# A change to a kernel

A Trainium2 kernel in Tile. Each change is traced through the code before it is run; then its result is given, and at the end why.

## The inputs

From the reference program:

~~~python
D_MODEL = 1024
BATCH = 1
SEQ = 512
DEPTH = 1
CHUNK = 64
N_MEM = 256
EPS = 1e-6
NEG_INF = -1e30
N_NORMS = 6
BRANCH_DIM = D_MODEL // 2
N_BRANCH = 3
HEAD_DIM = 64
A_Q_HEADS = BRANCH_DIM // HEAD_DIM
A_KV_HEADS = 2
A_GROUP = A_Q_HEADS // A_KV_HEADS
A_Q_DIM = A_Q_HEADS * HEAD_DIM
A_KV_DIM = A_KV_HEADS * HEAD_DIM
WINDOW = 128
WINDOW_CHUNKS = WINDOW // CHUNK
ATT_BLOCK = 128
SGU_CHUNK = 128
SGU_GROUPS = 4
SGU_DIM = BRANCH_DIM
SGU_GROUP_DIM = SGU_DIM // SGU_GROUPS
POOL_WINDOWS = (2, 4, 8, 16)
POOL_GROUPS = 4
POOL_DIM = BRANCH_DIM
POOL_GROUP_DIM = POOL_DIM // POOL_GROUPS
IN_SIZES = (A_Q_DIM, A_KV_DIM, A_KV_DIM, SGU_DIM, SGU_DIM, POOL_DIM, N_BRANCH * D_MODEL)
IN_DIM = A_Q_DIM + 2 * A_KV_DIM + 2 * SGU_DIM + POOL_DIM + N_BRANCH * D_MODEL
MEM_HEADS = 4
MEM_HEAD_DIM = 128
MEM_DIM = MEM_HEADS * MEM_HEAD_DIM
D_FF = 4 * D_MODEL
kernel_name = "hybrid_gated_parallel_streaming_trunk"
_drawn_inputs = setup_inputs
def setup_inputs(seed: int = 0) -> dict:
    key = jax.random.key(seed)
    ks = jax.random.split(key, 20)
    f32 = jnp.float32
    def dense(k, shape, fan_in):
        return jax.random.normal(k, shape, f32) * (fan_in ** -0.5)
    return {
        "x": jax.random.normal(ks[0], (BATCH, SEQ, D_MODEL), f32),
        "mem": jax.random.normal(ks[1], (BATCH, N_MEM, D_MODEL), f32),
        "g_norm": 1.0 + 0.1 * jax.random.normal(ks[2], (DEPTH, N_NORMS, D_MODEL), f32),
        "g_mem": 1.0 + 0.1 * jax.random.normal(ks[3], (DEPTH, D_MODEL), f32),
        "w_in": dense(ks[4], (DEPTH, D_MODEL, IN_DIM), D_MODEL),
        "attn_sinks": 0.5 * jax.random.normal(ks[5], (DEPTH, A_Q_HEADS), f32),
        "w_spatial": dense(ks[6], (DEPTH, SGU_GROUPS, SGU_CHUNK, SGU_CHUNK), SGU_CHUNK),
        "b_spatial": 1.0 + 0.1 * jax.random.normal(ks[7], (DEPTH, SGU_GROUPS, SGU_CHUNK), f32),
        "g_sgu": 1.0 + 0.1 * jax.random.normal(ks[8], (DEPTH, SGU_DIM), f32),
        "w_pool": dense(ks[9], (DEPTH, POOL_GROUPS, POOL_GROUP_DIM, POOL_GROUP_DIM), POOL_GROUP_DIM),
        "pool_scale": 1.0 + 0.1 * jax.random.normal(ks[10], (DEPTH, POOL_DIM), f32),
        "w_branch": dense(ks[11], (DEPTH, N_BRANCH, BRANCH_DIM, D_MODEL), BRANCH_DIM),
        "w_out": dense(ks[12], (DEPTH, D_MODEL, D_MODEL), D_MODEL),
        "w_q_mem": dense(ks[13], (DEPTH, D_MODEL, MEM_DIM), D_MODEL),
        "w_kv_mem": dense(ks[14], (DEPTH, D_MODEL, 2 * MEM_DIM), D_MODEL),
        "w_o_mem": dense(ks[15], (DEPTH, MEM_DIM, D_MODEL), MEM_DIM),
        "w_up": dense(ks[16], (DEPTH, D_MODEL, D_FF), D_MODEL),
        "w_down": dense(ks[17], (DEPTH, D_FF, D_MODEL), D_FF),
    }
def setup_inputs(seed=0):
    import zlib
    import numpy as np
    out = dict(_drawn_inputs(seed))
    spreads = {}
    factors = {'attn_sinks': 23.983}
    for name, (base, spread) in spreads.items():
        noise = np.random.default_rng([zlib.crc32(name.encode()), seed]).standard_normal(out[name].shape)
        drawn = base * np.exp(spread * noise) if base else spread * noise
        out[name] = __import__('jax').numpy.asarray(drawn.astype(out[name].dtype))
    for name, factor in factors.items():
        out[name] = (out[name] * factor).astype(out[name].dtype)
    return out
~~~

## The kernel

This version passes the check below. Parts that the changes do not touch are left out, as marked.

~~~python
import math
from contextlib import ExitStack
import numpy as np
import concourse.bass as bass
import concourse.tile as tile
from concourse import mybir
from concourse._compat import with_exitstack
F32 = mybir.dt.float32
F32R = mybir.dt.float32r
AF = mybir.ActivationFunctionType
ALU = mybir.AluOpType
AX = mybir.AxisListType
P = 128
D = 1024
S = 512
NT = S // P
KD = D // P
HALF = 256
M = 256
EPS = 1e-6
NEG = -8e30
NSLOT, NHALF, NBIG = 29, 9, 8
NRING, NMORE = 6, 2
WARM = 10
LAG = 2
FILL0 = 2
AHEAD = 4
UPK, UP0 = 4, 5
NPAIR = (2, 4, 4, 4)
FIRST = (0, 4, 12, 20, 28)
T_Q = 0
T_K = T_Q + 4
T_V = T_K + 1
T_SV = T_V + 1
T_SU = T_SV + 4
T_PC = T_SU + 4
T_GATE = T_PC + 4
T_BR = T_GATE + 24
T_OUT = T_BR + 12
T_QM = T_OUT + 8
T_KM = T_QM + 4
T_VM = T_KM + 4
T_OM = T_VM + 4
T_UP = T_OM + 4
T_DN = T_UP + 32
START = (T_K, T_V, T_Q)
N_W = T_DN + 32
C_ID, C_MA, C_M0, C_RC = 0, 128, 384, 640
C_N = 672
V_G, V_GM, V_PS = 0, 48, 56
V_N = 60
@with_exitstack
def trunk(ctx: ExitStack, tc: tile.TileContext, xT, xt0, memT, wst, cst, vec, rows, wsp, wpl, out):
    nc = tc.nc
    tn = ctx.enter_context(tc.tile_pool(name="tn", bufs=1))
    per = ctx.enter_context(tc.tile_pool(name="per", bufs=1))
    wp = ctx.enter_context(tc.tile_pool(name="wp", bufs=1))
    sl = ctx.enter_context(tc.tile_pool(name="sl", bufs=1))
    pp = ctx.enter_context(tc.tile_pool(name="pp", bufs=8, space=bass.MemoryType.PSUM))
    cs = per.tile([P, C_N], F32, name="cs")
    vc = per.tile([P, 64], F32, name="vc")[:, :V_N]
    ident = cs[:, C_ID:C_ID + P]
    ones = tn.tile([P, 1], F32, name="ones")
    mhalf = tn.tile([P, 4], F32, name="mhalf")
    def slot(name, dt=F32, shape=None):
        return sl.tile(shape or [P, S], dt, name=name, tag="slot", bufs=NSLOT)
    late = []
    def half(name):
        return late[0].tile([P, HALF], F32, name=name, tag="half", bufs=NHALF)
    def tiny(name, bufs=3):
        return tn.tile([P, 4], F32, name=name, tag=name, bufs=bufs)
    def pair(name, shape=None):
        return slot(name + "h", F32R, shape), slot(name + "l", F32R, shape)
    def pair_of(pool, name):
        return tuple(pool.tile([P, S], F32R, name=name + z, tag="act", bufs=2 * KD) for z in "hl")
    def bank(name="ps"):
        return pp.tile([P, 512], F32, name=name, tag="ps")
    keep = tc.keep_in_program_order
    def mm(*args, **kw):
        keep(nc.tensor.matmul(*args, **kw))
    def turn(o, i):
        keep(nc.tensor.transpose(o, i, ident))
    wdma = {}
    nparts = [0]
    def parts_of(name, shape=None):
        nparts[0] += 1
        pool, n = (late[0], NMORE) if late and nparts[0] % 4 == 0 else (wp, NRING)
        return tuple(pool.tile(shape or [P, 1024], F32R, name=f"w{c}{name}", tag=f"w{c}", bufs=n) for c in ("hi", "lo"))
    def wraw(i):
        return wp.tile([P, 1024], F32, name=f"wraw{i}", tag="wraw", bufs=2)
    def wtiles(i):
        return wraw(i), *parts_of(i)
    def wtile(i, fence=()):
        raw, hi, lo = wtiles(i)
        wdma[i] = nc.sync.dma_start(raw, wst[i]).ins
        with ExitStack() as c:
            for ins in fence:
                c.enter_context(tc.issue_after(ins))
            split(hi, lo, raw)
        return hi, lo
    def after(i, dst, src):
        with tc.issue_after(wdma[i]):
            nc.sync.dma_start(dst, src)
    def free(ins):
        return ins
    def split(hi, lo, src, order=free):
        return (order(nc.scalar.copy(hi, src)).ins,
                order(nc.vector.tensor_tensor(lo, src, hi.bitcast(F32), op=ALU.subtract)).ins)
    def split_scaled(hi, lo, src, g, order=free):
        order(nc.scalar.activation(hi, src, AF.Identity, scale=g))
        order(nc.vector.scalar_tensor_tensor(lo, src, g, hi.bitcast(F32), op0=ALU.mult, op1=ALU.subtract))
    def mm3(o, a, b, first, last):
        mm(o, lhsT=a[0], rhs=b[0], start=first, stop=False)
        mm(o, lhsT=a[0], rhs=b[1], start=False, stop=False)
        mm(o, lhsT=a[1], rhs=b[0], start=False, stop=last)
    def blk(w, j, n=P):
        return tuple(z[:, j * n:(j + 1) * n] for z in w)
    def cut(act, lo, hi):
        return tuple(z[:, lo:hi] for z in act)
    def halfcut(hf):
        return hf * HALF, (hf + 1) * HALF
    def gemm(w, act, j0, nk, ps, lo=0, hi=S):
        for k in range(nk):
            mm3(ps, blk(w, j0 + k), cut(act[k], lo, hi), k == 0, k == nk - 1)
    def sqacc(sacc, src, first, n, eng=None, order=free):
        if first:
            order(nc.scalar.activation(sacc, src, AF.Square))
        else:
            sq = half("sq") if n == HALF else slot("sq")
            order(nc.scalar.activation(sq, src, AF.Square))
            order((eng or nc.vector).tensor_tensor(sacc, sacc, sq, op=ALU.add))
    class Rstd:
        def __init__(self, sacc, n, dim=D):
            self.t = n // P
            ps = bank()
            for i in range(self.t):
                mm(ps[:, i:i + 1], lhsT=sacc[:, i * P:(i + 1) * P], rhs=ones, start=True, stop=True)
            ms, self.rs = tiny("ms"), tiny("rs", 4)
            nc.vector.tensor_scalar(ms[:, :self.t], ps[:, :self.t], 1.0 / dim, EPS, op0=ALU.mult, op1=ALU.add)
            nc.gpsimd.tensor_tensor(self.rs[:, :self.t], ms[:, :self.t], mhalf[:, :self.t], op=ALU.pow)
        def spread(self):
            ps = bank()
            for i in range(self.t):
                mm(ps[:, i * P:(i + 1) * P], lhsT=self.rs[:, i:i + 1].broadcast_to([P, P]), rhs=ident,
                   start=True, stop=True)
            return ps[:, :self.t * P]
        def copied(self):
            n = self.t * P
            t = half("rb") if n == HALF else slot("rb")
            self.end = nc.vector.tensor_copy(t, self.spread()).ins
            return t
    with ExitStack() as c1:
        a = c1.enter_context(tc.tile_pool(name="a", bufs=1))
        def whole(name, dt=F32, shape=None):
            return a.tile(shape or [P, 4, HALF], dt, name=name, tag="s", bufs=8)
        rows2 = [a.tile([P, 2, S], F32, name=f"xr{i}", tag="wq", bufs=4) for i in range(4)]
        prob = {0: whole("s0")}
        warm, ps = slot("warm"), bank()
        nc.vector.memset(warm[:, :P], 0.0)
        nc.vector.memset(ones, 1.0)
        nc.vector.memset(mhalf, -0.5)
        for _ in range(WARM):
# ... lines 163 to 165 left out
        sink = tn.tile([P, 8], F32, name="sink")
# ... lines 167 to 187 left out
        for k in range(KD):
            if k == 3:
                split(*raw[2][1:], raw[2][0], keep)
            sqacc(sacc, x0[k], k == 0, S, order=keep)
        def block(i, w=None, fence=()):
            ps = bank()
            gemm(w or wtile(i, fence), xg, 0, KD, ps)
            return ps
        def scaled(ps, name):
            t = slot(name)
            nc.vector.tensor_tensor(t, ps, rb0, op=ALU.mult)
            return t
# ... lines 200 to 208 left out
        def slot1(name, dt=F32, shape=None):
            return a.tile(shape or [P, S], dt, name=name, tag="slot1", bufs=4)
# ... lines 211 to 219 left out
        def quad(name, dt=F32R):
            return a.tile([P, 4, S], dt, name=name, tag="y", bufs=4)
        yah, yal = quad("yah"), quad("yal")
        nsink = tn.tile([P, 8], F32, name="nsink")
# ... lines 224 to 228 left out
        def products(n):
            ks = max(n - 1, 0) * P
            ps = {(h, bp): bank() for bp in range(2) for h in range(2)}
            for b in range(4):
                for x, y, z in ((0, 0, 0), (0, 1, 1), (1, 0, 2)):
                    for h in range(2):
                        r = slice(h * 64, (h + 1) * 64)
                        mm(ps[h, b // 2][:, b % 2 * 256:(b % 2 + 1) * 256], lhsT=q[b][x][r, n * P:(n + 1) * P],
                           rhs=kk[y][r, ks:ks + 256], start=z == 0, stop=z == 2)
            for h in range(2):
                raws[2 * n + h] = [ps[h, bp] for bp in range(2)]
# ... lines 240 to 258 left out
        def normalised(i):
            es, den, rd = stats[i]
            nc.vector.tensor_tensor(den, den, es, op=ALU.add)
            nc.vector.reciprocal(rd, den)
            for b in range(4):
                z = prob[i][:, b, :]
                nc.scalar.activation(z, z, AF.Identity, scale=rd[:, b:b + 1])
        def turned(i):
            n, h = units[i]
            ptr[i] = tuple(whole(f"t{i}{z}", F32R, [P, 2, S]) for z in "hl")
            for kb in range(2 if n else 1):
                pt = bank()
                for b in range(4):
                    turn(pt[:, b * P:(b + 1) * P], prob[i][:, b, kb * P:(kb + 1) * P])
                ends[i] = split(*(z[:, kb, :] for z in ptr[i]), pt)
        def mixed(i):
            n, h = units[i]
            r = slice(h * 64, (h + 1) * 64)
            ks = max(n - 1, 0)
            po = bank()
            nb = 2 if n else 1
            for kb in range(nb):
                mm3(po, (vh[:, ks + kb, :], vl[:, ks + kb, :]), tuple(z[:, kb, :] for z in ptr[i]), kb == 0, kb == nb - 1)
            po4 = po[r].rearrange("p (b i) -> p b i", b=4)
            split(yah[r, :, n * P:(n + 1) * P], yal[r, :, n * P:(n + 1) * P], po4)
        def fence(j):
            i = j - FILL0 - AHEAD
            if i >= 0:
                return exps[min(i, len(exps) - 1)], maxed[min(i, len(exps) - 1)]
            return qend if j > 1 else (r0.end,)
        ssv = tn.tile([P, NT], F32, name="ssv")
        vn, wsv = [], []
        def vgate(t):
            if not wsv:
                wsv.extend(wtile(T_SV + i, fence(8 + i)) for i in range(4))
            ps = bank()
            for k in range(KD):
                mm3(ps, cut(xg[k], t * P, (t + 1) * P), blk(wsv[k // 2], k % 2, 512), k == 0, k == KD - 1)
            vn.append(ps)
        def vgelu(t):
            gv = slot1(f"gv{t}")
            nc.scalar.activation(gv, vn[t], AF.Gelu_apprx_tanh, scale=r0.rs[:, t:t + 1])
            nc.scalar.activation(slot("sq"), gv, AF.Square, accum_out=ssv[:, t:t + 1])
            vn[t] = gv
        c, u = quad("c", F32), quad("u", F32)
        def into(z, g, i, j):
            nc.vector.tensor_tensor(z[:, g, :], block(i, None, fence(j)), rb0, op=ALU.mult)
# ... lines 306 to 359 left out
        nc.gpsimd.tensor_tensor(rsv, msv, mhalf, op=ALU.pow)
        def sub(o, p, q):
            nc.vector.tensor_tensor(o, p, q, op=ALU.subtract)
        def add(o, p, q):
            nc.vector.tensor_tensor(o, p, q, op=ALU.add)
        def mul(o, p, q):
            nc.vector.tensor_tensor(o, p, q, op=ALU.mult)
        def each(y):
            return [tuple(z[:, b, :] for z in y) for b in range(4)]
        ys = {0: each((yah, yal))}
        ncr = tn.tile([P, NT], F32, name="nrs")
        nc.vector.tensor_scalar_mul(ncr, r0.rs, -1.0)
        xs = {i: tuple(whole(f"x{i}{z}", F32R) for z in "hl") for i in (5, 7, 6, 3)}
        def quarters(j):
            lo, hi = rows2[j], rows2[2 + j]
            with tc.issue_after(exps[-1]):
                for i in range(2):
                    for r, k in ((lo, 2 * j + i), (hi, 4 + 2 * j + i)):
                        nc.scalar.activation(r[:, i, :], r[:, i, :], AF.Identity, scale=vc[:, V_G + k:V_G + k + 1])
            a0, a1, b0, b1 = lo[:, :, :HALF], lo[:, :, HALF:], hi[:, :, :HALF], hi[:, :, HALF:]
            def cast(i, src, sign=None):
                h, l = (z[:, 2 * j:2 * j + 2, :] for z in xs[i])
                if sign:
                    split_scaled(h, l, src, sign)
                else:
                    split(h, l, src)
            sub(b1, b1, a1)
            cast(5, b1)
            sub(a1, a0, a1)
            cast(7, a1)
            add(a0, a0, b1)
            cast(6, a0, -1.0)
            sub(b0, a0, b0)
            cast(3, b0)
        def block_of(i, j, tb):
            t = slice(tb * P, (tb + 1) * P)
            if i in xs:
                return tuple(z[:, j, t] for z in xs[i])
            hf, k = {1: (0, j), 2: (0, 4 + j), 4: (1, 4 + j)}[i]
            return tuple(z[:, hf * HALF + tb * P:hf * HALF + (tb + 1) * P] for z in xg[k])
        wq, sg, acc, pss = {}, {}, {}, {}
        def quarter(n, ab, of="wq"):
            got = []
            for pp in range(2):
                t = (a.tile([P, 1024], F32, name=f"wq{ab}", tag="wq", bufs=4) if of == "wq" else wraw(f"q{ab}"))
                nc.sync.dma_start(t, wst[T_GATE + 8 * n + 2 * ab + pp])
                got.append(t)
            return got
        def gathered(n):
            wq[0], wq[1] = quarter(n, 0), quarter(n, 1)
        def plus(q, n, ab):
            for pp in range(2):
                nc.gpsimd.dma_start(q[pp], wst[T_GATE + 8 * n + 2 * ab + pp], accum_op=ALU.add)
# ... lines 413 to 442 left out
        GROUP = {1: "y", 6: "y", 7: "y", 4: "y", 5: "z", 3: "z", 2: "x"}
        AT = {1: (0, 0), 2: (0, 0), 6: (0, 1), 3: (0, 1), 7: (1, 1), 4: (1, 0)}
        def gproduct(n, i, ws):
            for tb in range(2):
                g = GROUP[i]
# ... lines 448 to 470 left out
                if i in (2, 3, 4, 7):
                    nc.scalar.activation(z, ps if i == 4 else z, AF.Sigmoid, scale=(ncr if cc else r0.rs)[:, t:t + 1])
                    if n == 0:
                        mul(acc[t, cc], acc[t, cc], z)
        def bunit(n, cc, t, ws):
            ps = bank()
            for b in range(4):
                mm3(ps, cut(ys[n][b], t * P, (t + 1) * P), cut(ws[b // 2], b % 2 * 512, b % 2 * 512 + 512), b == 0, b == 3)
            if n == 0:
                acc[t, cc] = slot(f"acc{t}{cc}")
                nc.scalar.copy(acc[t, cc], ps)
            else:
                z = sg[t, cc]
                mul(z, z, ps)
                add(acc[t, cc], acc[t, cc], z)
        def bready(n, cc):
            return [wtile(T_BR + 4 * n + 2 * cc + p) for p in range(2)]
        def spatial():
            yb = quad("ybh"), quad("ybl")
            ys[1] = each(yb)
            for g in range(4):
                ps = bank()
                for n in range(NT):
                    mm(ps[:, n * P:(n + 1) * P], lhsT=vn[n][:, g * P:(g + 1) * P], rhs=wsT[:, g, :], start=True, stop=True)
                t = slot(f"sp{g}")
                nc.vector.tensor_tensor(t.rearrange("p (n i) -> p n i", n=NT), ps.rearrange("p (n i) -> p n i", n=NT),
                                        bsp[:, g:g + 1, :].broadcast_to([P, NT, P]), op=ALU.add)
                mul(t, t, u[:, g, :])
                split(*ys[1][g], t)
        def pooled():
            ps = [bank() for _ in range(4)]
            for g in range(4):
                mm(ps[g], lhsT=wpool[:, g, :], rhs=c[:, g, :], start=True, stop=True)
            yc = quad("ych"), quad("ycl")
            ys[2] = each(yc)
            for g in range(4):
                split_scaled(*ys[2][g], ps[g], vc[:, V_PS + g:V_PS + g + 1])
        mg = []
        def merged(hf):
            if not mg:
                mg.extend(pair(f"mg{k}") for k in range(KD))
# ... lines 512 to 524 left out
        G = [1, 5, 2, 6, 7, 4, 3]
        steps = [("B", 0, 0), ("B", 0, 1), ("S",), ("P",)] + [("G", 0, i) for i in G] + [("G", 1, i) for i in G] + [
            ("B", 1, 0), ("B", 1, 1)] + [("G", 2, i) for i in G] + [("E", 0), ("E", 1)]
        got = {}
        def prepare(st):
            if st == ("B", 0, 1):
                quarters(0)
                for t in range(NT):
                    nc.vector.scalar_tensor_tensor(vn[t], vn[t], rsv[:, t:t + 1], gsg, op0=ALU.mult, op1=ALU.mult)
            if st == ("S",):
                quarters(1)
                gathered(0)
            if st[0] == "B":
                return bready(*st[1:])
            if st[0] == "G":
                return gready(*st[1:])
            if st[0] == "E":
                return bready(2, st[1])
        for n in range(-2, len(steps)):
            if n + 2 < len(steps):
                got[n + 2] = prepare(steps[n + 2])
            if n < 0:
                continue
            st = steps[n]
            if st[0] == "B":
                for t in range(NT):
                    bunit(*st[1:], t, got[n])
            if st[0] == "S":
                spatial()
            if st[0] == "P":
                pooled()
            if st[0] == "G":
                gproduct(*st[1:], got[n])
        e = got[len(steps) - 2], got[len(steps) - 1]
        for t in range(NT):
            for cc in range(2):
# ... lines 561 to 563 left out
    late.append(ctx.enter_context(tc.tile_pool(name="late", bufs=1)))
    x, xend = {}, {}
    def gvec(i, k):
        return vc[:, V_G + i * KD + k:V_G + i * KD + k + 1]
    def rstd(ss, name):
        ms, rs = tiny("ms")[:, 0:1], tiny(name, NT)[:, 0:1]
        nc.vector.scalar_tensor_tensor(ms, ss[:, 0:1], EPS, ss[:, 1:2], op0=ALU.add, op1=ALU.add)
        nc.gpsimd.tensor_tensor(rs, ms, mhalf[:, 0:1], op=ALU.pow)
        return rs
    def squares(ss, c, src):
        nc.scalar.activation(slot("sq"), src, AF.Square, scale=1.0 / 32, accum_out=ss[:, c:c + 1])
    def residual(t, ss, yg):
        rs = rstd(ss, "ry")
        for c in range(2):
            xend[t] = nc.vector.scalar_tensor_tensor(x[t][c], yg[c], rs, x[t][c], op0=ALU.mult, op1=ALU.add).ins
    def factor(t):
        ss = tiny("sx")
        for c in range(2):
            squares(ss, c, x[t][c])
        return rstd(ss, "rx")
    def by_channel(hf, dst, gi):
        for k in range(0, KD, 2):
            pt = bank()
            for j in range(2):
                for tb in range(2):
                    turn(pt[:, j * HALF + tb * P:j * HALF + (tb + 1) * P],
                         x[2 * hf + tb][k // 4][:, (k % 4 + j) * P:(k % 4 + j + 1) * P])
            for j in range(2):
                nc.scalar.activation(cut(dst[k + j], *halfcut(hf))[0], pt[:, j * HALF:(j + 1) * HALF], AF.Identity,
                                     scale=gvec(gi, k + j))
            for j in range(2):
                hi, lo = cut(dst[k + j], *halfcut(hf))
                nc.vector.scalar_tensor_tensor(lo, pt[:, j * HALF:(j + 1) * HALF], gvec(gi, k + j), hi.bitcast(F32),
                                               op0=ALU.mult, op1=ALU.subtract)
    with ExitStack() as c2:
        m = c2.enter_context(tc.tile_pool(name="m", bufs=1))
        def big(name, dt=F32, shape=None):
            return m.tile(shape or [P, 4, HALF], dt, name=name, tag="big", bufs=NBIG)
        ssm = half("ssm")
        mh = [(big(f"mh{i}", F32R), big(f"ml{i}", F32R)) for i in range(2)]
        mx = [tuple(z[:, k % 4, :] for z in mh[k // 4]) for k in range(KD)]
        mt = {}
        def fetched(k):
            mt[k] = half(f"mt{k}")
            nc.gpsimd.dma_start(mt[k], memT[k * P:(k + 1) * P, :])
        def memory(k):
            if k + 4 < KD:
                fetched(k + 4)
            split_scaled(*mx[k], mt[k], vc[:, V_GM + k:V_GM + k + 1])
            sqacc(ssm, mt[k], k == 0, M, nc.gpsimd)
        for k in range(4):
            fetched(k)
        def grow(name, at):
            g = big(name, F32, [P, 1024])
            nc.gpsimd.dma_start(g, rows[0:1, at:at + 1024].broadcast_to([P, 1024]))
            return g
# ... lines 620 to 622 left out
        def projected(c, t):
            ps = bank()
            for k in range(KD):
                mm3(ps, cut(mg[k], t * P, (t + 1) * P), blk(wout[c, k // 2], k % 2, 512), k == 0, k == KD - 1)
            if c == 0:
                sss[t] = tiny("sy", NT)
            squares(sss[t], c, ps)
            ygs[t, c] = slot("yg") if c else yg0[t // 2][:, t % 2, :]
            mul(ygs[t, c], ps, g1[:, c * 512:(c + 1) * 512])
            if c:
                residual(t, sss[t], (ygs[t, 0], ygs[t, 1]))
        xm = [pair_of(m, f"xm{k}") for k in range(KD)]
        for c in range(2):
            for p in range(4):
                wout[c, p] = wtile(T_OUT + 4 * c + p)
            for t in range(NT):
# ... lines 639 to 653 left out
                if (c, t) == (1, 2):
                    rbm = rm.copied()
        km = [pair(f"km{h}", [P, 2, M]) for h in range(2)]
        kend = []
        def keys(h):
            ps = bank()
            gemm(wtile(T_KM + h), mx, 0, KD, ps[:, :M], 0, M)
            t = half("kt")
            nc.vector.tensor_tensor(t, ps[:, :M], rbm, op=ALU.mult)
            kend.append(split(*(z[:, h % 2, :] for z in km[h // 2]), t))
        by_channel(0, xm, 2)
        for h in range(4):
# ... lines 666 to 670 left out
        rsc = [tn.tile([P, NT], F32, name=f"rsc{i}") for i in range(2)]
# ... lines 672 to 675 left out
        def act(name, shape=None, dt=F32R):
            return m.tile(shape or [P, S], dt, name=name, tag="act", bufs=2 * KD)
        def queries(*hs):
            w, ps = [wtile(T_QM + h) for h in hs], [bank() for h in hs]
            for k in range(KD):
                for z, p in zip(w, ps):
                    mm3(p, blk(z, k), xm[k], k == 0, k == KD - 1)
            for h, p in zip(hs, ps):
                qm[h] = pair(f"qm{h}")
                qend[h] = split(*qm[h], p)
# ... lines 686 to 701 left out
        def values(t):
            if not wvm:
                wvm.extend(wtile(T_VM + i, ()) for i in range(4))
            ps = bank()
            for k in range(KD):
                mm3(ps, cut(mx[k], t * P, (t + 1) * P), blk(wvm[k // 2], k % 2, 512), k == 0, k == KD - 1)
            vm[t] = pair(f"vm{t}")
            split_scaled(*vm[t], ps, rm.rs[:, t:t + 1])
        def mturned(h):
            for kb in range(2):
                pt = bank()
                for t in range(NT):
                    turn(pt[:, t * P:(t + 1) * P], sx[h][t // 2][:, t % 2, kb * P:(kb + 1) * P])
                ptm[h, kb] = (act(f"p{h}{kb}h"), act(f"p{h}{kb}l")) if h < 2 else pair(f"p{h}{kb}")
                split(*ptm[h, kb], pt)
        def mmixed(h):
            po = bank()
            for kb in range(2):
                mm3(po, cut(vm[kb], h * P, (h + 1) * P), ptm[h, kb], kb == 0, kb == 1)
            om[h] = act(f"om{h}h"), act(f"om{h}l")
            oend[h] = split(*om[h], po)
        values(0)
        for h in range(3):
# ... lines 725 to 738 left out
        g3 = grow("g3", 3080)
        xf = [pair(f"xf{k}") for k in range(KD)]
        wom.update({i: wtile(T_OM + i, oend[0]) for i in (1, 3)})
        pso = {}
        def attention(t, p):
            if p == 0:
                pso[t] = [bank() for _ in range(2)]
            for c in range(2):
                for h in range(2 * p, 2 * p + 2):
                    mm3(pso[t][c], cut(om[h], t * P, (t + 1) * P), blk(wom[2 * c + p], h % 2, 512), h == 0, h == 3)
            if p == 0:
                return
# ... lines 751 to 755 left out
        attention(0, 0)
        mmixed(2)
        mmixed(3)
        attention(1, 0)
        attention(0, 1)
        attention(1, 1)
        attention(2, 0)
        attention(2, 1)
        by_channel(0, xf, 4)
        attention(3, 0)
        attention(3, 1)
    with ExitStack() as c3:
        f = c3.enter_context(tc.tile_pool(name="f", bufs=1))
        dr = c3.enter_context(tc.tile_pool(name="dr", bufs=1, space=bass.MemoryType.DRAM))
        rel = {}
        def relu2(ps, i, lo, hi):
            r, j = divmod(i, 4)
            if r not in rel:
                rel[r] = f.tile([P, 4, S], F32, name=f"r{r}", tag="r", bufs=2)
            z = rel[r][:, j, lo:hi]
            nc.scalar.activation(z, ps[:, :hi - lo], AF.Relu)
            nc.scalar.activation(z, z, AF.Square)
        def whole(name):
            return f.tile([P, 1024], F32, name=name, tag="q", bufs=8)
        qs = {}
        def tiles_of(g, ab):
            n = NPAIR[g] // 2
            at = T_DN + FIRST[g] + (2 * ab[0] + ab[1]) * n
            return range(at, at + n)
        def loads(g, *quarters):
            for ab in quarters:
                qs[g, ab] = []
                for pp, i in enumerate(tiles_of(g, ab)):
                    q = whole(f"q{ab[0]}{ab[1]}")
                    qs[g, ab].append(q)
                    wdma[i] = nc.sync.dma_start(q, wst[i]).ins
                    if ab == (0, 1):
                        nc.gpsimd.dma_start(q, wst[tiles_of(g, (1, 1))[pp]], accum_op=ALU.add)
        wup = [wtile(T_UP + i, oend[2 + i // 2] if i < 4 else ()) for i in range(UP0)]
        pss = [bank() for _ in range(UPK)]
        for k in range(KD):
            for j in range(UPK):
                mm3(pss[j][:, :HALF], blk(wup[j], k), cut(xf[k], 0, HALF), k == 0, k == KD - 1)
        for i in range(UPK):
            relu2(pss[i], i, 0, HALF)
        by_channel(1, xf, 4)
        for j in range(UPK, UP0):
            ps = bank()
            gemm(wup[j], xf, 0, KD, ps[:, :HALF], 0, HALF)
            relu2(ps, j, 0, HALF)
        loads(0, (0, 0), (0, 1))
        for j in range(UP0):
            ps = bank()
            gemm(wup[j], xf, 0, KD, ps[:, :HALF], HALF, S)
            relu2(ps, j, HALF, S)
        xd = dr.tile([S, D], F32, name="xd")
        for t in range(NT):
            for c in range(2):
                nc.sync.dma_start(xd[t * P:(t + 1) * P, c * 512:(c + 1) * 512], x[t][c])
        rq, rq32 = (tn.tile([P, NT], F32, name=z) for z in ("rq", "rq32"))
        for t in range(NT):
            rx = factor(t)
            nc.vector.tensor_tensor(rq[:, t:t + 1], rx, rx, op=ALU.mult)
        nc.vector.tensor_scalar_mul(rq32, rq, 1.0 / 32)
        def up(i, w):
            ps = bank()
            gemm(w, xf, 0, KD, ps)
            relu2(ps, i, 0, S)
        acc, sums = {}, {}
        def sub(o, p, q):
            nc.vector.tensor_tensor(o, p, q, op=ALU.subtract)
        def add(o, p, q):
            nc.vector.tensor_tensor(o, p, q, op=ALU.add)
        def halves(g, a):
            n = NPAIR[g]
            r, j = divmod(FIRST[g] + a * n, 4)
            return rel[r][:, j:j + n, :HALF], rel[r][:, j:j + n, HALF:]
        def parts(g, src, name):
            act = tuple(z[:, :NPAIR[g], :] for z in parts_of(f"a{name}", [P, 4, HALF]))
            split(*act, src)
            return act
        def ready(g, i):
            def new(name):
                sums[g, name] = f.tile([P, 4, HALF], F32, name=name, tag="s", bufs=2)[:, :NPAIR[g], :]
                return sums[g, name]
            def plus(ab, of):
                for q, i in zip(qs[g, ab], tiles_of(g, of)):
                    nc.gpsimd.dma_start(q, wst[i], accum_op=ALU.add)
            a0, a1 = halves(g, 0)
            if i == 1:
                first, second = a0, (0, 0)
            if i == 7:
                first, second = new("s3"), (0, 1)
                sub(first, a0, a1)
            if i > 1 and i != 7:
                b0, b1 = halves(g, 1)
            if i == 5:
                first, second = new("s1"), (0, 0)
                sub(first, b1, a1)
            if i == 6:
                first, second = sums[g, "s1"], (0, 0)
                add(first, first, a0)
            if i == 4:
                first, second = b1, (0, 0)
            if i == 3:
                first, second = sums[g, "s1"], (1, 1)
                sub(first, first, b0)
            if i == 2:
                first, second = b0, (1, 0)
            act, ws = parts(g, first, i), []
            for q in qs[g, second]:
                w = parts_of(f"b{i}")
                split(*w, q)
                ws.append(w)
            if i in (1, 5, 6):
                plus((0, 0), {1: (0, 1), 5: (1, 1), 6: (1, 0)}[i])
            return act, ws
        def product(g, i, act, ws):
            for tb in range(2):
                ps = bank()
                for j in range(NPAIR[g]):
                    mm3(ps, tuple(z[:, j, tb * P:(tb + 1) * P] for z in act), cut(ws[j // 2], j % 2 * 512, j % 2 * 512 + 512),
                        j == 0, j == NPAIR[g] - 1)
                if g == 0:
                    acc[i, tb] = (slot(f"m{i}{tb}") if i not in (1, 7) else
                                  f.tile([P, S], F32, name=f"m{i}{tb}", tag="m", bufs=4))
                    nc.scalar.copy(acc[i, tb], ps)
                else:
                    add(acc[i, tb], acc[i, tb], ps)
        RESULT = {(0, 0): 2, (0, 1): 3, (1, 0): 4, (1, 1): 7}
        def combine(i):
            for tb in range(2):
                p = {n: acc[n, tb] for n in range(1, 8)}
                if i == 6:
                    sub(p[6], p[6], p[1])
                    sub(p[7], p[6], p[7])
                if i == 4:
                    sub(p[4], p[4], p[7])
                    sub(p[7], p[7], p[5])
                    sub(p[5], p[6], p[5])
                if i == 3:
                    sub(p[3], p[5], p[3])
                if i == 2:
                    add(p[2], p[2], p[1])
        xt, gy, eh = {}, [], []
        def down(act, ws):
            finish = None
            for t in range(NT):
                hf, tb = divmod(t, 2)
                got, last = [], t == NT - 1
                order = keep if t >= NT - 2 else free
                for lo, hi in ((0, 512), (512, 896), (896, 1024)) if last else ((0, 512), (512, 1024)):
                    n, c = hi - lo, lo // 512
                    ps = bank()[:, :n]
                    for j in range(4):
                        mm3(ps, cut(act[j], t * P, (t + 1) * P), cut(ws[j], lo, hi), j == 0, j == 3)
                    yv = acc[RESULT[hf, c], tb][:, lo - 512 * c:hi - 512 * c]
                    if hi == D:
                        gain(got[0], order)
                    order(nc.vector.tensor_tensor(yv, yv, ps, op=ALU.add))
                    s2 = tiny("s2")[:, 0:1]
                    nc.scalar.activation(slot("sq")[:, :n], yv, AF.Square, scale=rq32[:, t:t + 1], accum_out=s2)
                    got.append((lo, hi, yv, slot("yg")[:, :n], s2))
                    if finish and lo == 0:
                        finish()
                finish = ended(t, got, order)
            finish()
        def gain(part, order):
            lo, hi, yv, yg, _ = part
            c = lo // 512
            order(nc.vector.tensor_tensor(yg, yv, gy[c][:, lo - 512 * c:hi - 512 * c], op=ALU.mult))
        def ended(t, got, order):
            rs, rr, ms = tiny("rst", 2)[:, 0:1], tiny("rr", 2)[:, 0:1], tiny("m2")[:, 0:1]
            order(nc.vector.scalar_tensor_tensor(ms, got[0][4], EPS, got[1][4], op0=ALU.add, op1=ALU.add))
            gain(got[1], order)
            if len(got) > 2:
                m2, ms = ms, tiny("m2")[:, 0:1]
                order(nc.vector.tensor_tensor(ms, got[2][4], m2, op=ALU.add))
            nc.gpsimd.tensor_tensor(rs, ms, mhalf[:, 0:1], op=ALU.pow)
            if len(got) > 2:
                gain(got[2], order)
            def finish():
                order(nc.vector.tensor_tensor(rr, rs, rq[:, t:t + 1], op=ALU.mult))
                for lo, hi, yv, yg, _ in got:
                    order(nc.vector.scalar_tensor_tensor(yv, yg, rr, xt[t][:, lo:hi], op0=ALU.mult, op1=ALU.add))
                    if hi % 512 == 0:
                        hf, tb = divmod(t, 2)
                        nc.sync.dma_start(out[t * P:(t + 1) * P, hi - 512:hi], acc[RESULT[hf, hi // 512 - 1], tb])
            return finish
        steps = [("M", 0, 1), ("U", 5), ("M", 0, 5), ("M", 0, 7), ("M", 0, 6), ("U", 6), ("M", 0, 4), ("M", 0, 3), ("U", 7),
                 ("M", 0, 2)]
        for g in range(1, 4):
            u = FIRST[g] + 4
            steps += [("U", u), ("U", u + 1), ("M", g, 1), ("U", u + 2), ("U", u + 3), ("M", g, 7), ("U", u + 4), ("M", g, 5)]
            if g < 3:
                steps += [("U", u + 5), ("M", g, 6), ("U", u + 6), ("M", g, 4), ("U", u + 7), ("M", g, 3), ("M", g, 2)]
        steps += [("M", 3, 6), ("U", 29), ("M", 3, 4), ("U", 30), ("U", 31), ("M", 3, 3), ("M", 3, 2)] + [("D",)]
        def prepare(st):
            if st[0] == "U":
                return wtile(T_UP + st[1])
            if st[0] == "D":
                gy.extend(slot(f"gy{c}") for c in range(2))
                for c in range(2):
                    nc.sync.dma_start(gy[c], rows[0:1, 1032 + c * 512:1032 + (c + 1) * 512].broadcast_to([P, 512]))
                ws = [wtile(T_DN + FIRST[4] + j) for j in range(4)]
                for t in range(NT):
                    xt[t] = whole(f"xt{t}")
                    nc.sync.dma_start(xt[t], xd[t * P:(t + 1) * P, :])
                return ws
            if st[0] == "M":
                g, i = st[1:]
                if st[1:] == (0, 1):
                    loads(0, (1, 1), (1, 0))
                got = ready(g, i)
                if i == 4 and g < 3:
                    loads(g + 1, (0, 0), (0, 1))
                if i == 2 and g < 3:
                    loads(g + 1, (1, 1), (1, 0))
                return got
        got = {}
        for n in range(-2, len(steps)):
            if n + 2 < len(steps):
                got[n + 2] = prepare(steps[n + 2])
            if n < 0:
                continue
            st = steps[n]
            if st[0] == "U":
                up(st[1], got.pop(n))
                if st[1] >= FIRST[4]:
                    eh.append(pair(f"e{st[1]}"))
                    split(*eh[-1], rel[7][:, st[1] - FIRST[4], :])
            elif st[0] == "M":
                product(st[1], st[2], *got.pop(n))
                if st[1] == 3:
                    combine(st[2])
            else:
                down(eh, got.pop(n))
def _stationary(w, cols):
    k = w.shape[0] // P
    return [np.ascontiguousarray(w[:, c].reshape(k, P, P).transpose(1, 0, 2)).reshape(P, k * P) for c in cols]
def _stream(w_in, w_branch, w_out, w_q_mem, w_kv_mem, w_o_mem, w_up, w_down):
    r = np.arange
    blocks = lambda o, n: [r(o + i * P, o + (i + 1) * P) for i in range(n)]
    heads = [np.concatenate([r(b * 64, b * 64 + 64), r((4 + b) * 64, (4 + b) * 64 + 64)]) for b in range(4)]
    moving = lambda w: [np.ascontiguousarray(w[2 * i * P:2 * (i + 1) * P].reshape(2, P, 512).transpose(1, 0, 2))
                        .reshape(P, 1024) for i in range(4)]
    two = lambda w, k, c: np.concatenate([w[(k + j) * P:(k + j + 1) * P, c * 512:(c + 1) * 512] for j in range(2)], axis=1)
    t = _stationary(w_in, heads + blocks(512, 2))
    t += moving(w_in[:, 1280:1792])
    t += _stationary(w_in, blocks(768, 4))
    t += _stationary(w_in, blocks(1792, 4))
    for n in range(3):
        w = w_in[:, 2304 + n * D:2304 + (n + 1) * D]
        t += [two(w, 4 * a + 2 * p, c) for a in range(2) for c in range(2) for p in range(2)]
    for n in range(3):
        wb = w_branch[n]
        if n == 0:
            wb = wb[np.concatenate(heads)]
        t += [two(wb, 2 * p, c) for c in range(2) for p in range(2)]
    t += [two(w_out, 2 * p, c) for c in range(2) for p in range(4)]
    t += _stationary(w_q_mem, blocks(0, 4))
    t += _stationary(w_kv_mem, blocks(0, 4))
    t += moving(w_kv_mem[:, 512:])
    t += [two(w_o_mem, 2 * p, c) for c in range(2) for p in range(2)]
    t += _stationary(w_up, blocks(0, 32))
    t += [two(w_down, FIRST[g] + NPAIR[g] * a + 2 * p, c) for g in range(4) for a in range(2) for c in range(2)
          for p in range(NPAIR[g] // 2)]
    t += [w_down[i * P:(i + 1) * P] for i in range(FIRST[4], 32)]
    return np.stack(t)
def _constants():
    c = np.zeros((P, C_N), np.float32)
    c[:, C_ID:C_ID + P] = np.eye(P)
    q = np.arange(P)[:, None] // 64
    k = np.arange(256)[None, :] // 64
    c[:, C_MA:C_MA + 256] = np.where((k <= q + 2) & (k >= q), 0.0, NEG)
    c[:, C_M0:C_M0 + 256] = np.where(k <= q, 0.0, NEG)
    c[:, C_RC:C_RC + 16] = 1.0 / (np.arange(16) + 1.0)
    return c
def kernel(**inputs):
# ... lines 1035 to 1039 left out
    arrays = {
        "xT": np.ascontiguousarray(v["x"][0].T),
        "xt0": np.ascontiguousarray(v["x"][0]),
        "memT": np.ascontiguousarray(v["mem"][0].T),
        "wst": _stream(**w),
        "cst": _constants(),
        "vec": np.ascontiguousarray(np.concatenate(
            [cols(v["g_norm"][0]), cols(v["g_mem"][0]), cols(v["pool_scale"][0])], axis=1)),
        "rows": np.concatenate([v["attn_sinks"][0], v["b_spatial"][0].reshape(-1), v["g_sgu"][0],
                                v["g_norm"][0, 5], v["g_norm"][0, 1], v["g_norm"][0, 3]])[None, :],
        "wsp": np.ascontiguousarray(v["w_spatial"][0].transpose(2, 0, 1)),
        "wpl": np.ascontiguousarray(v["w_pool"][0].transpose(1, 0, 2)),
    }
    nc = bacc.Bacc("TRN2", target_bir_lowering=False, num_devices=1)
    args = [nc.dram_tensor(k, a.shape, mybir.dt.from_np(a.dtype), kind="ExternalInput").ap()
            for k, a in arrays.items()]
    args.append(nc.dram_tensor("out", (S, D), F32, kind="ExternalOutput").ap())
# ... lines 1057 to 1061 left out
~~~

## The check

Each version is built for the chip and then run in the instruction-level simulator with its race detector on. The run must end, and the outputs must be finite and agree with the reference within bounds. A version can fail by a data race, a semaphore race, a deadlock, NaN or inf, wrong values, a read of memory that it has not written, or a refusal by the build. The simulator fills memory that was never written with NaN and refuses most reads of bytes that still belong to an earlier tile. Tile gives a tile its slot at its first write; tiles of one tag take their slots in the order in which the code first writes them, while other ready work may be reordered; a deadlock over slots is found when the kernel is built.

## Change 1, to the kernel above

~~~diff
--- before.py
+++ after.py
@@ -20,7 +20,7 @@
 EPS = 1e-6
 NEG = -8e30
 NSLOT, NHALF, NBIG = 29, 9, 8
-NRING, NMORE = 6, 2
+NRING, NMORE = 6, 1
 WARM = 10
 LAG = 2
 FILL0 = 2
@@ -66,7 +66,7 @@
         return sl.tile(shape or [P, S], dt, name=name, tag="slot", bufs=NSLOT)
     late = []
     def half(name):
-        return late[0].tile([P, HALF], F32, name=name, tag="half", bufs=NHALF)
+        return late[1].tile([P, HALF], F32, name=name, tag="half", bufs=NHALF)
     def tiny(name, bufs=3):
         return tn.tile([P, 4], F32, name=name, tag=name, bufs=bufs)
     def pair(name, shape=None):
@@ -84,10 +84,13 @@
     nparts = [0]
     def parts_of(name, shape=None):
         nparts[0] += 1
-        pool, n = (late[0], NMORE) if late and nparts[0] % 4 == 0 else (wp, NRING)
+        pool, n = (late[0], NMORE) if late and nparts[0] % (NRING + NMORE) == 0 else (wp, NRING)
         return tuple(pool.tile(shape or [P, 1024], F32R, name=f"w{c}{name}", tag=f"w{c}", bufs=n) for c in ("hi", "lo"))
+    nraw = [0]
     def wraw(i):
-        return wp.tile([P, 1024], F32, name=f"wraw{i}", tag="wraw", bufs=2)
+        nraw[0] += 1
+        pool = late[0] if late and nraw[0] % 2 else wp
+        return pool.tile([P, 1024], F32, name=f"wraw{i}", tag="wraw", bufs=2)
     def wtiles(i):
         return wraw(i), *parts_of(i)
     def wtile(i, fence=()):
@@ -597,6 +600,7 @@
                                                op0=ALU.mult, op1=ALU.subtract)
     with ExitStack() as c2:
         m = c2.enter_context(tc.tile_pool(name="m", bufs=1))
+        late.append(m)
         def big(name, dt=F32, shape=None):
             return m.tile(shape or [P, 4, HALF], dt, name=name, tag="big", bufs=NBIG)
         ssm = half("ssm")
@@ -768,6 +772,10 @@
         f = c3.enter_context(tc.tile_pool(name="f", bufs=1))
         dr = c3.enter_context(tc.tile_pool(name="dr", bufs=1, space=bass.MemoryType.DRAM))
         rel = {}
+        def sub(o, p, q):
+            nc.vector.tensor_tensor(o, p, q, op=ALU.subtract)
+        def add(o, p, q):
+            nc.vector.tensor_tensor(o, p, q, op=ALU.add)
         def relu2(ps, i, lo, hi):
             r, j = divmod(i, 4)
             if r not in rel:
@@ -776,7 +784,7 @@
             nc.scalar.activation(z, ps[:, :hi - lo], AF.Relu)
             nc.scalar.activation(z, z, AF.Square)
         def whole(name):
-            return f.tile([P, 1024], F32, name=name, tag="q", bufs=8)
+            return f.tile([P, 1024], F32, name=name, tag="q", bufs=4)
         qs = {}
         def tiles_of(g, ab):
             n = NPAIR[g] // 2
@@ -786,7 +794,7 @@
             for ab in quarters:
                 qs[g, ab] = []
                 for pp, i in enumerate(tiles_of(g, ab)):
-                    q = whole(f"q{ab[0]}{ab[1]}")
+                    q = wraw(f"q{ab}") if ab[0] else whole(f"q{ab[0]}{ab[1]}")
                     qs[g, ab].append(q)
                     wdma[i] = nc.sync.dma_start(q, wst[i]).ins
                     if ab == (0, 1):
@@ -821,11 +829,88 @@
             ps = bank()
             gemm(w, xf, 0, KD, ps)
             relu2(ps, i, 0, S)
+        xs = {5: [cut(xf[j], HALF, S) for j in range(4)]}
+        def quarters():
+            def joined(hf, c):
+                t = (f.tile([P, 4, HALF], F32, name=f"x{hf}{c}", tag="s", bufs=2) if hf else
+                     f.tile([P, 4, HALF], F32, name=f"x{hf}{c}", tag="q", bufs=4))
+                for j in range(4):
+                    h, l = cut(xf[4 * c + j], *halfcut(hf))
+                    add(t[:, j, :], h.bitcast(F32), l.bitcast(F32))
+                return t
+            def new(i):
+                h, l = (f.tile([P, 4, HALF], F32R, name=f"xs{i}{z}", tag="xs", bufs=6) for z in "hl")
+                xs[i] = [(h[:, j, :], l[:, j, :]) for j in range(4)]
+                return h, l
+            a21, a22 = joined(1, 0), joined(1, 1)
+            sub(a22, a22, a21)
+            a11 = joined(0, 0)
+            sub(a21, a11, a21)
+            split(*new(7), a21)
+            for j in range(4):
+                split(*xs[5][j], a22[:, j, :])
+            add(a11, a11, a22)
+            split_scaled(*new(6), a11, -1.0)
+            a12 = joined(0, 1)
+            sub(a12, a11, a12)
+            split(*new(3), a12)
+        def two_ready(i):
+            w0, w1 = (wraw(T_UP + i + j) for j in range(2))
+            for j, w in enumerate((w0, w1)):
+                nc.sync.dma_start(w, wst[T_UP + i + j])
+            l, r = slice(0, 512), slice(512, 1024)
+            got = {}
+            def cast(w, *ps):
+                part = parts_of(f"u{ps[0]}")
+                split(*(cut(part, 0, 512 * len(ps))), w[:, :512 * len(ps)])
+                for n, p in enumerate(ps):
+                    got[p] = cut(part, 512 * n, 512 * n + 512)
+            cast(w0, 1, 2)
+            add(w0[:, l], w0[:, l], w1[:, l])
+            add(w1[:, l], w1[:, l], w1[:, r])
+            cast(w1, 7, 3)
+            add(w1[:, r], w0[:, l], w1[:, r])
+            add(w0[:, r], w1[:, r], w0[:, r])
+            cast(w0, 5, 4)
+            cast(w1[:, r], 6)
+            return got
+        def two(i, ws):
+            r, j = divmod(i, 4)
+            if r not in rel:
+                rel[r] = f.tile([P, 4, S], F32, name=f"r{r}", tag="r", bufs=2)
+            z = rel[r]
+            c11, c12, c21, c22 = (z[:, j + c, h * HALF:(h + 1) * HALF] for h in range(2) for c in range(2))
+            xa = {1: [cut(xf[k], 0, HALF) for k in range(4)], 2: [cut(xf[4 + k], 0, HALF) for k in range(4)],
+                  4: [cut(xf[4 + k], HALF, S) for k in range(4)], **xs}
+            y, x2, z5 = (bank()[:, :HALF] for _ in range(3))
+            def one(p, ps):
+                first = p in (1, 2, 5)
+                for k in range(4):
+                    w1, a1 = blk(ws[p], k), xa[p][k]
+                    for n, (q1, q2) in enumerate(((0, 0), (0, 1), (1, 0))):
+                        mm(ps, lhsT=w1[q1], rhs=a1[q2], start=first and k == 0 and n == 0, stop=k == 3 and n == 2,
+                           skip_group_check=not first)
+            one(1, y)
+            nc.scalar.copy(c11, y)
+            one(2, x2)
+            add(c11, c11, x2)
+            nc.scalar.activation(c11, c11, AF.Relu)
+            one(6, y)
+            nc.scalar.copy(c12, y)
+            one(5, z5)
+            one(7, y)
+            nc.scalar.copy(c22, y)
+            add(c22, c22, z5)
+            def rest():
+                one(4, y)
+                nc.scalar.activation(c21, y, AF.Relu)
+                one(3, z5)
+                add(c12, c12, z5)
+                nc.scalar.activation(z[:, j, :], z[:, j, :], AF.Square)
+                nc.scalar.activation(z[:, j + 1, :], z[:, j + 1, :], AF.Relu, scale=-1.0)
+                nc.scalar.activation(z[:, j + 1, :], z[:, j + 1, :], AF.Square)
+            return rest
         acc, sums = {}, {}
-        def sub(o, p, q):
-            nc.vector.tensor_tensor(o, p, q, op=ALU.subtract)
-        def add(o, p, q):
-            nc.vector.tensor_tensor(o, p, q, op=ALU.add)
         def halves(g, a):
             n = NPAIR[g]
             r, j = divmod(FIRST[g] + a * n, 4)
@@ -862,6 +947,8 @@
                 sub(first, first, b0)
             if i == 2:
                 first, second = b0, (1, 0)
+            if i in (2, 3):
+                loads(g, second)
             act, ws = parts(g, first, i), []
             for q in qs[g, second]:
                 w = parts_of(f"b{i}")
@@ -870,8 +957,10 @@
             if i in (1, 5, 6):
                 plus((0, 0), {1: (0, 1), 5: (1, 1), 6: (1, 0)}[i])
             return act, ws
-        def product(g, i, act, ws):
+        def product(g, i, act, ws, between=None):
             for tb in range(2):
+                if tb and between:
+                    between()
                 ps = bank()
                 for j in range(NPAIR[g]):
                     mm3(ps, tuple(z[:, j, tb * P:(tb + 1) * P] for z in act), cut(ws[j // 2], j % 2 * 512, j % 2 * 512 + 512),
@@ -942,17 +1031,17 @@
                         hf, tb = divmod(t, 2)
                         nc.sync.dma_start(out[t * P:(t + 1) * P, hi - 512:hi], acc[RESULT[hf, hi // 512 - 1], tb])
             return finish
-        steps = [("M", 0, 1), ("U", 5), ("M", 0, 5), ("M", 0, 7), ("M", 0, 6), ("U", 6), ("M", 0, 4), ("M", 0, 3), ("U", 7),
-                 ("M", 0, 2)]
+        steps = [("M", 0, 1), ("U", 5), ("M", 0, 5), ("M", 0, 7), ("M", 0, 6), ("V", 6), ("M", 0, 4), ("M", 0, 3), ("M", 0, 2)]
         for g in range(1, 4):
             u = FIRST[g] + 4
-            steps += [("U", u), ("U", u + 1), ("M", g, 1), ("U", u + 2), ("U", u + 3), ("M", g, 7), ("U", u + 4), ("M", g, 5)]
-            if g < 3:
-                steps += [("U", u + 5), ("M", g, 6), ("U", u + 6), ("M", g, 4), ("U", u + 7), ("M", g, 3), ("M", g, 2)]
-        steps += [("M", 3, 6), ("U", 29), ("M", 3, 4), ("U", 30), ("U", 31), ("M", 3, 3), ("M", 3, 2)] + [("D",)]
+            steps += [("V", u), ("M", g, 1), ("V", u + 2), ("M", g, 7), ("V", u + 4), ("M", g, 5), ("M", g, 6), ("V", u + 6),
+                      ("M", g, 4), ("M", g, 3), ("M", g, 2)]
+        steps += [("D",)]
         def prepare(st):
             if st[0] == "U":
                 return wtile(T_UP + st[1])
+            if st[0] == "V":
+                return two_ready(st[1])
             if st[0] == "D":
                 gy.extend(slot(f"gy{c}") for c in range(2))
                 for c in range(2):
@@ -964,32 +1053,33 @@
                 return ws
             if st[0] == "M":
                 g, i = st[1:]
-                if st[1:] == (0, 1):
-                    loads(0, (1, 1), (1, 0))
                 got = ready(g, i)
                 if i == 4 and g < 3:
                     loads(g + 1, (0, 0), (0, 1))
-                if i == 2 and g < 3:
-                    loads(g + 1, (1, 1), (1, 0))
                 return got
-        got = {}
-        for n in range(-2, len(steps)):
-            if n + 2 < len(steps):
-                got[n + 2] = prepare(steps[n + 2])
-            if n < 0:
-                continue
-            st = steps[n]
+        got, rest = {}, None
+        for n in range(2):
+            got[n] = prepare(steps[n])
+        for n, st in enumerate(steps):
             if st[0] == "U":
                 up(st[1], got.pop(n))
-                if st[1] >= FIRST[4]:
-                    eh.append(pair(f"e{st[1]}"))
-                    split(*eh[-1], rel[7][:, st[1] - FIRST[4], :])
+                quarters()
+            elif st[0] == "V":
+                rest = two(st[1], got.pop(n))
             elif st[0] == "M":
-                product(st[1], st[2], *got.pop(n))
+                product(st[1], st[2], *got.pop(n), rest)
+                if rest and steps[n - 1][1] >= FIRST[4]:
+                    for j in range(2):
+                        i = steps[n - 1][1] + j
+                        eh.append(pair(f"e{i}"))
+                        split(*eh[-1], rel[7][:, i - FIRST[4], :])
+                rest = None
                 if st[1] == 3:
                     combine(st[2])
             else:
                 down(eh, got.pop(n))
+            if n + 2 < len(steps):
+                got[n + 2] = prepare(steps[n + 2])
 def _stationary(w, cols):
     k = w.shape[0] // P
     return [np.ascontiguousarray(w[:, c].reshape(k, P, P).transpose(1, 0, 2)).reshape(P, k * P) for c in cols]
~~~

### Trace

1. The hunks, in order.
   - `NMORE` 2→1: tags `whi`/`wlo` in pool `late`.
   - `half` draws from `late[1]`.
   - `parts_of` picks `late` on every 7th call; `wraw` alternates between `late` and `wp`.
   - `late.append(m)` at the start of `c2`.
   - `sub`/`add` move up in `c3`.
   - Tag `q` goes from 8 to 4 bufs; quarters with `ab[0]` true go to `wraw`.
   - New `quarters`, `two_ready`, `two`: tags `s` (2 bufs), `q`, new `xs` (6 bufs), three banks per `two`.
   - `ready` calls `loads(g, second)` for i in (2, 3).
   - `product` gains `between`.
   - `steps`, `prepare` and the main loop change: a prepare now follows the execution of step n.

2. Space after `c1`. Pool `late` held 9×1 KiB of halves and 2×2×4 KiB of parts = 25 KiB. It now holds 8 KiB of parts and 2×4 KiB of `wraw` = 16 KiB. Pool `m` gains the 9 KiB, so `c2` is level. Pool `f` was q 32 + r 16 + s 8 + m 8 = 64 KiB; it is now q 16 + xs 24 + r 16 + s 8 + m 8 = 72 KiB. Then `c3` goes from 89 to 88 KiB. No space refusal comes from the printed tags.

3. `late[1]` and lifetimes. Does any `half` run before `late.append(m)` or after `m` closes? `ssm`, `mt`, `kt` and `rb` are in `c2`. In `c3`, `factor` calls `squares`, which uses `slot("sq")`. The printed lines never reach `half` outside `c2`.

4. Is the algebra of `two` right? With B11=`w0[:, l]`, B21=`w0[:, r]`, B12=`w1[:, l]`, B22=`w1[:, r]` and S = B11+B12+B22, the parts are: 1: B11, 2: B21, 5: B11+B12, 7: B12+B22, 3: B22, 6: S, 4: S+B21. The activations are 7: A11−A21, 5: A22−A21, 6: −(A11+A22−A21), 3: A11+A22−A21−A12. Bank `y` runs P1, P1+P6, P1+P6+P7 = A21·B11 − A22·S; adding P4 gives A21·B11 + A22·B21 = C21. `c22` = that third sum + P5 = −C22, and `c12` = P1+P6+P5+P3 = −C12. The `AF.Relu, scale=-1.0` on column j+1 turns both back. The values would be correct.

5. Continued accumulation. `start=first and k == 0 and n == 0` is False for 6, 7, 4, 3, after `y` was started by product 1 and `z5` by product 5. The Trainium skill's PSUM page says a matmul without the first flag adds where the written bit is set, and that a synchronised read in mid-group is allowed. `y`, `x2` and `z5` are separate banks, so no other start clears their bits. Only `skip_group_check` is not on that page.

6. The part ring. With 6 + 1 slots, part n waits until a slot of its pool is free, which is part n−7's if the parts are released in order. Around g=1: V10 (4), M17 (3), V12 (4), M15 (3). M15 waits on M17's three, which PE uses earlier. M16's three wait on three of V12's four, finished by `rest` inside M15's product. V14 waits on V12's remaining one and M15's three. Each waits on earlier PE work, so this ring by itself is satisfiable in `c3`.

7. Tag `r` has 2 bufs. V12's first write of `rel[3]` waits for `rel[1]`, whose last read is M16's `add(first, first, a0)`, prepared after V12. That add needs only M15's split of `s1`, whose part waits on M17, before V12. As other ready work may be reordered, the add can go ahead; no cycle is shown here.

8. Tag `s` has 2 bufs. Which tiles take it, and in what order? The loop executes step n and then runs `got[n + 2] = prepare(steps[n + 2])`. Steps 0 to 5 are M01, U5, M05, M07, M06, V6.
   - Before the loop: prepare M01 and U5; no `s` tile (for i == 1, `first` is `a0`).
   - n=0: product M01, then prepare M05: `first, second = new("s1"), (0, 0)`, the first `s` tile, written by `sub(first, b1, a1)`.
   - n=1: `up(5)`, then `quarters()`: `a21, a22 = joined(1, 0), joined(1, 1)`. With `hf` = 1 each is tag `s`: x10 and x11, the second and third tiles. Then prepare M07: `new("s3")`, the fourth.

9. Can x11 get a slot? `s1` has one and x10 the other. Can x10 be released first? Its later readers start with `sub(a22, a22, a21)`, which reads x11 as well, and `sub(a21, a11, a21)` follows. So x10 lives until x11 has been written and cannot be the one to go.

10. Can `s1` be released first? It is read and rewritten by M06 (`first, second = sums[g, "s1"], (0, 0)`) and by M03 (`first, second = sums[g, "s1"], (1, 1)`, then `sub(first, first, b0)`); its last reader is the split of M03's activations. Could that split run early, through reordering? Count parts: M06 has 2 (numbers 1, 2), V6 has 4 (3–6), M04 has 2 (7, 8), and M03's activation part is number 9. It waits for number 2, M06's weight part, whose reader is M06's product on PE.

11. Can M06's product run? `mm` goes through `keep`, so PE takes M07's product before M06's. M07's activations are split from `s3`, written by `sub(first, a0, a1)`. Tiles of one tag are first written in code order, so `s3` comes after x11. The circle is: x11 waits for `s1`; `s1` waits for M03's split; that waits for a part held by M06's product; that waits behind M07's product; that waits for `s3`; that waits for x11.

12. Does the 6/1 pool split let a part jump this? The six non-multiples of seven share six `wp` slots, and each multiple of seven reuses the single `late` slot. Part 9 gets no slot before M06's product, whatever the phase. The circle stands regardless of which calls land in `late`.

13. Could the version before have met this? There `s` held only `s1` and `s3` per group, exactly 2; the new `joined(1, ·)` tiles add two while `s1` is live. If `quarters` had run before M05's preparation, two slots would have been enough for `a21` and `a22`; the loop puts it after.

14. Remaining places. Tag `q` in g=0: two loaded tiles plus x00 and x01 fill 4. Tag `xs`: three pairs fill 6. `eh` waits for `xf` slots, which free after V30, and V30 needs no `eh`. `wraw` now has 4 buffers. No earlier fault appears in these.

15. Weighing. The algebra, PSUM accumulation and space close. The slot cycle in tag `s` at the first `quarters()` call holds on every schedule, since no reordering supplies a third slot and the PE order is fixed. The forecast is that the build finds a deadlock over slots at x11. Hidden lines of `c2`, with the part ring one shorter, could only add another fault.

Verdict before the run: it deadlocks (chance of passing: 4 in 100).

### Result

The version deadlocked.

~~~text
DeadlockException: Deadlock detected!
Tile wraw86_5022 (needed by I-5024, InstDMACopy from kernel.py::860) is waiting for a slot of tag 'wraw' of pool 'late' (bufs=2); all of that tag's slots are held by wraw84_4807, wrawq(1, 1)_4937.
Tile q00_4857 (needed by I-4858, InstDMACopy from kernel.py::799) is waiting for a slot of tag 'q' of pool 'f' (bufs=4); all of that tag's slots are held by q00_4444, q01_4446, x00_4718, x01_4741.
Tile wraw87_5023 (needed by I-5025, InstDMACopy from kernel.py::860) is waiting for a slot of tag 'wraw' of pool 'wp' (bufs=2); all of that tag's slots are held by wraw85_4808, wrawq(1, 0)_4994.
Tile x11_4712 (needed by I-4713, InstTensorTensor from kernel.py::778) is waiting for a slot of tag 's' of pool 'f' (bufs=2); all of that tag's slots are held by s1_4669, x10_4707.
If the tiles on a line above must be live at the same time, raise bufs= for their tag or give some of them another tag.
  line 1147, in kernel: with tile.TileContext(nc) as tc:
~~~

## Trying a fix

Steps 8 to 13 found this fault. The line for x11_4712 is theirs: tag 's' (bufs=2), held by s1_4669 and x10_4707. The 'q' and two 'wraw' lines follow from it. U5 and `quarters` must come before M05's preparation; a third slot costs 4 KiB.

~~~diff
--- before.py
+++ after.py
@@ -1032,5 +1032,5 @@
                         nc.sync.dma_start(out[t * P:(t + 1) * P, hi - 512:hi], acc[RESULT[hf, hi // 512 - 1], tb])
             return finish
-        steps = [("M", 0, 1), ("U", 5), ("M", 0, 5), ("M", 0, 7), ("M", 0, 6), ("V", 6), ("M", 0, 4), ("M", 0, 3), ("M", 0, 2)]
+        steps = [("U", 5), ("M", 0, 1), ("M", 0, 5), ("M", 0, 7), ("M", 0, 6), ("V", 6), ("M", 0, 4), ("M", 0, 3), ("M", 0, 2)]
         for g in range(1, 4):
             u = FIRST[g] + 4
~~~

With U5 first, x10 and x11 take both `s` slots, and neither of their last reads needs `s1` or `s3`. Then `s1` takes x10's slot and `s3` the next. M01 reads only `rel[0]`, so swapping is harmless; U5 and M01 still use three parts of seven, two waiting at most on early `wup` products. Space is unchanged. The risk is a later hidden fault, in the reuse of `rel`, the continued PSUM groups or their check. Chance of passing: 80 in 100.

The patched version passed the check.

The run confirms that U5 and `quarters` placed first leave no slot deadlock, and that no fault hid behind it in the simulator; the patched version was not run on a chip. It cures the fault and keeps the change. In the code, M05's preparation now comes after U5 and `quarters`, so `s1` waits for a slot that `x10` or `x11` held. "must come before" is too strong: one joined tile in another tag would also break the circle. Lines in the other hunks were not tested alone.

## Why change 1 failed

The deciding rule is that tiles of one tag are first written in code order, and a slot returns only after its tile's last use. With two slots in tag `s`, both `joined(1, ·)` tiles live at once need every older `s` tile released without help from any later one. This comes from the code's buffer counts and the stated rule of the tag. Before the change, one group's `s1` and `s3` were the tag's whole demand, and `up(5)` took no `s` tile.

On a chip. The build stops while the instructions are being ordered, so no program exists and nothing reaches a chip.

The trace in hindsight. Steps 8 to 11 decided it and hold. Step 12's slot claim stands: any seven consecutive calls include exactly one multiple of seven, so part 9 gets no slot before M06's product in whichever pool it falls. The patched version bears out step 13's order and, by having built, the space, and, in the simulator, the algebra and the skipped group checks. The trace did not forecast the `wraw` and `q` lines.

To carry over. When a step moved into a software-pipelined loop takes tiles of a tag already in use, list which tiles the prepared-ahead steps hold at that point, and check that the slots left hold all the new tiles that must be live together, or that an older holder can be released without any tile that is still waiting.
